# A change to a kernel

A Trainium2 kernel in raw Bass. Each change is traced through the code before it is run; then its result is given, and at the end why.

## The inputs

From the reference program:

~~~python
D_MODEL = 1024
BATCH = 1
SEQ = 512
DEPTH = 1
D_MIX = D_MODEL
D_MLSTM = D_MIX // 2
D_POOL = D_MIX - D_MLSTM
N_MLSTM_HEADS = 4
HEAD_DIM = D_MLSTM // N_MLSTM_HEADS
POOL_WINDOWS = (2, 4, 8, 16)
N_POOL_GROUPS = len(POOL_WINDOWS)
POOL_GROUP_DIM = D_POOL // N_POOL_GROUPS
N_DIRS = 2
N_GATE_COLS = N_DIRS * 2 * N_MLSTM_HEADS
D_IN_PROJ = 4 * D_MLSTM + N_GATE_COLS + D_POOL
D_FF = 4 * D_MODEL
CHUNK = 128
EPS = 1e-6
SSD_EXPAND = 2
D_INNER = SSD_EXPAND * D_MODEL
SSD_HEAD_DIM = 64
SSD_HEADS = D_INNER // SSD_HEAD_DIM
SSD_GROUPS = 4
SSD_HEADS_PER_GROUP = SSD_HEADS // SSD_GROUPS
SSD_STATE = 128
SSD_CONV = 4
SSD_CHUNK = 128
SSD_CONV_DIM = D_INNER + 2 * SSD_GROUPS * SSD_STATE
MLA_HEADS = 16
MLA_Q_LORA = 256
MLA_KV_LORA = 128
MLA_NOPE = 64
MLA_ROPE = 32
MLA_QK_DIM = MLA_NOPE + MLA_ROPE
MLA_V_DIM = 64
MLA_WIDTH = MLA_HEADS * MLA_V_DIM
ROPE_THETA = 10000.0
ATTN_Q_BLOCK = 128
D_FF_2 = 2816
FFN_CONV = 3
NORM_EPS = 1e-6
OFF_Z = D_INNER
def setup_inputs(seed=0):
    out = dict(first_inputs(seed))
    for name, value in second_inputs(seed + 1).items():
        if name != "x":
            out[name + "_2"] = value
    return out
def setup_inputs(seed=0):
    import zlib
    import numpy as np
    out = dict(_drawn_inputs(seed))
    spreads = {}
    factors = {'b_igate': 8.0,
     'g_head': 4.433,
     'norm_mix_g_2': 3.298,
     'conv_ssd_b_2': 4.123,
     'ssd_norm_g_2': 19.63,
     'q_a_norm_g_2': 8.0,
     'kv_a_norm_g_2': 8.0,
     'q_norm_g_2': 8.0,
     'k_norm_g_2': 8.0,
     'gate_b_2': 8.0,
     'norm_ffn_g_2': 11.54,
     'conv_ffn_b_2': 12.9,
     'd_skip_2': 42.096}
    for name, (base, spread) in spreads.items():
        noise = np.random.default_rng([zlib.crc32(name.encode()), seed]).standard_normal(out[name].shape)
        drawn = base * np.exp(spread * noise) if base else spread * noise
        out[name] = __import__('jax').numpy.asarray(drawn.astype(out[name].dtype))
    for name, factor in factors.items():
        out[name] = (out[name] * factor).astype(out[name].dtype)
    return out
~~~

## The kernel

This version passes the check below. Parts that the changes do not touch are left out, as marked.

~~~python
import numpy as np
import concourse.bass as bass
import concourse.mybir as mybir
P = 128
S = 512
D = 1024
KT = D // P
TOK = S // P
EPS = 1e-6
H1, DH = 4, 128
G1 = 36
WINDOWS = (2, 4, 8, 16)
SSD_H, SSD_P, SSD_G, XS_T, BC_T, TAPS = 32, 64, 4, 16, 8, 4
QH, QK, NOPE, ROPE, VD = 16, 96, 64, 32, 64
HU = 8
# ... lines 16 to 37 left out
SLAB0, SLABS, FREED, PLACE, _freed, _freed_wide = {}, {}, {}, [], 0, 2
for _name, _whole, _first, _n in PLAN:
# ... lines 40 to 42 left out
        FREED[_name], _freed_wide = _freed_wide, _freed_wide + _n
    elif _name not in OWN_BANKS:
        FREED[_name], _freed = _freed, _freed + 2 * _n
# ... lines 46 to 49 left out
for _name, _n in [("c", 8), ("b_ada", 48), ("g_mix", 8), ("gate_bias", 1), ("g_head", 4), ("pool_scale", 4),
                  ("g_ffn", 8), ("g_final", 8), ("g_mix2", 8), ("conv_w", 96), ("conv_b", 24), ("dt_bias", 1),
                  ("a_log", 1), ("d_skip", 16), ("ssd_g", 16), ("qa_g", 2), ("kva_g", 1),
# ... lines 53 to 56 left out
def build(nc, x_d, slabs_d, ada_d, cols_d, gate_w_d, pool_w_d, consts_d, inv_d, rope_d, qkg_d, out_d):
# ... lines 58 to 60 left out
    K = 1024
    def at(name, shape, dt, offset):
        return nc.alloc_sbuf_tensor_at(name, [P] + shape, dt, offset=base + offset)
# ... lines 64 to 70 left out
    Z = A + 106 * K
# ... lines 72 to 76 left out
    ident16, causal16 = mask16[:, 0, :], mask16[:, 1, :]
# ... lines 78 to 83 left out
    pick = at("pick", [32], f32r, Z + 4928)
# ... lines 85 to 95 left out
    ada_chunk = [at(f"ada_chunk_{n}", [2048], f32, place) for n, place in enumerate(ADA_AT)]
    ada_sum = [at(f"ada_sum_{n}", [2048], f32, place) for n, place in enumerate((SUM1, SUM2))]
# ... lines 98 to 129 left out
    h3_hi, h3_lo = h3[:, 0:KT, :], h3[:, KT:, :]
# ... lines 131 to 135 left out
    xdt = at("xdt", [TOK, SSD_H * SSD_P], f32, 64 * K)
    cpad = at("cpad", [2, S + 4], f32, 0)
    cacc = at("cacc", [2, S], f32, 4 * K + 256)
    sm = at("sm", [1280], f32, A + 88 * K)
    p2 = [at(f"p2_{n}", [1280], f32, off) for n, off in enumerate((A + 93 * K, A + 98 * K, 0, 5 * K))]
    drow = at("drow", [4, S], f32, A + 88 * K)
# ... lines 142 to 147 stand in the diff
    zt = at("zt", [S], f32, A + 54 * K)
    rs_g = at("rs_g", [SSD_G, S], f32, A + 97 * K)
    sq_l = at("sq_l", [3, S], f32, 8 * K + 256)
    rs_l = at("rs_l", [2, S], f32, A + 99 * K)
    ys_hi = at("ys_hi", [XS_T, S], f32r, 64 * K)
    ys_lo = at("ys_lo", [XS_T, S], f32r, A)
# ... lines 154 to 160 left out
    tt = [at(f"tt_{n}", [HU, QK], f32, place) for n, place in enumerate((A + 48 * K, A + 51 * K, 80 * K))]
    tsq = [at(f"tsq_{n}", [HU, QK], f32, place) for n, place in enumerate((12 * K, 83 * K))]
# ... lines 163 to 174 left out
    p3 = [at(f"p3_{n}", [1280], f32, place) for n, place in enumerate((80 * K, A + 48 * K))]
# ... lines 176 to 186 left out
    banks = [nc.alloc_psum_tensor(f"bank{n}", [P, S], f32) for n in range(8)]
    sems = {}
    def sem(name):
        if name not in sems:
            sems[name] = nc.alloc_semaphore(name)
        return sems[name]
    def col(name, n=0, first=0, rows=P):
        return cols[first:first + rows, bass.ds(COLS[name] + n, 1)]
# ... lines 195 to 201 left out
        def tell(self, ins, name, value):
            ins.then_inc(sem(name), 1)
            self.eng.wait_ge(sem(name), value)
    def spans(back):
        out, used = [], 0
        for j in range(TOK):
            lo, hi = (0, P * (j + 1)) if back else (P * j, S)
            out.append((j, lo, hi, used))
            used += hi - lo
        return out
    def paired(back):
        out, used = [], 0
        for j in (1, 0, 2, 3) if back else (0, 1, 3, 2):
            lo, hi = (0, P * (j + 1)) if back else (P * j, S)
            out.append((j, lo, hi, used))
            used += hi - lo
        return out
    def score_rows(back):
        return ((4, 0, 256), (3, 256, 768), (2, 768, 1280)) if back else ((2, 0, 512), (3, 512, 1024), (4, 1024, 1280))
    def diagonals(a, back):
        first, wide = (P, a[:, 2 * P:]) if back else (7 * P, a[:, 0:8 * P])
        wide = wide.rearrange("p (r c) -> p r c", r=2)
        near = a[:, first:first + 2 * P].rearrange("p (r c) -> p r c", r=2)
        far = wide[:, :, 3 * P:] if back else wide[:, :, 0:P]
        return far, near
    pool_banks, turn_banks = [banks[n] for n in (2, 3, 5, 6)], [banks[n] for n in (7, 2, 3, 5)]
    group_banks, latent_banks = [banks[n] for n in (2, 3, 4, 7)], [banks[n] for n in (5, 6)]
    def group_total(g):
        return xbc[:, XS_T + g, :]
    def group_square(pair):
        return xbc[:, XS_T + (SSD_G if pair % 4 else 0) + pair // 4, :]
    def score_place(j):
# ... lines 234 to 240 stand in the diff
    def unit_product(eng, n):
        if n % 4 == 3 and n != 11:
            eng.wait_ge(sem("tile_done"), 2 * (UQ_AT + (UKV_AT,))[min(n // 4, 2)] + 2)
        else:
            eng.wait_ge(sem("unit_done"), n + 1 - (n > 3) - (n > 7))
    def width(n):
        return UQ_COLS if n in UQ_AT else SLAB
    block = nc.Block()
    with block:
        @block.sync
        def _(sp):
# ... lines 252 to 256 left out
            for n in range(N_SLABS):
# ... lines 258 to 266 left out
                if n == SLAB0["xbc"] + 1:
                    sp.wait_ge(sem("bank_free_wide"), FREED["ff2b"] + KT)
                    sp.dma_start(spill_x, x[:]).then_inc(sem("x_spilled"), 16)
                if n >= SLOTS:
                    sp.wait_ge(sem("tile_done"), 2 * (n - SLOTS) + 2)
                if n == SLAB0["mla"] + 3:
                    sp.wait_ge(sem("p3_made"), TOK * QH)
                    sp.wait_ge(sem("x_spilled"), 16)
# ... lines 275 to 288 left out
        def _(act):
            do = Steps(act, "act_step")
            n_sq, n_root = 0, 0
            def fn(out, in_, f, **kw):
                return act.activation(out, in_, f, **kw)
            def tile_ready(name, t):
                act.wait_ge(sem("tile_done"), 2 * SLAB0[name] + t + 1)
            def free(ins, name, t):
                do.tell(ins, "bank_free", FREED[name] + t + 1)
            def weight_head(n):
# ... lines 299 to 301 left out
                do.tell(fn(w_hi[:, n % SLOTS, 0:width(n)], raw[:, n % SLOTS, 0:width(n)], ACT.Copy), "w_head", n + 1)
# ... lines 303 to 309 left out
            def root(buf, totals=None, floor=eps):
# ... lines 311 to 318 left out
                if totals is None:
                    do.tell(fn(buf[:], banks[7][:], ACT.Sqrt, bias=floor), "root_ready", n_root)
                else:
                    do.tell(fn(rs_col, banks[7][:, 0:TOK], ACT.Sqrt, bias=floor), "root_ready", n_root)
            def root_copy(n):
                act.wait_ge(sem("root_spread"), n)
                do.tell(fn(rs[:], root_bank[:], ACT.Copy), "root_copied", n - 1)
# ... lines 326 to 328 left out
            def heads(stage, shift=None, place=h_hi):
                for k in range(KT):
# ... lines 331 to 333 left out
                    if shift is None:
                        do.tell(fn(place[:, k, :], src[:], ACT.Copy), "h_head", n)
                    else:
                        do.tell(fn(place[:, k, :], src[:], ACT.Identity, bias=mod[:, shift + k:shift + k + 1]), "h_head", n)
# ... lines 338 to 408 left out
            for n in range(2 * H1):
                exponentials1(n)
                for name, t in BESIDE[n]:
                    if name == "u":
                        act.wait_ge(sem("u_zeroed"), 1)
                        tile_ready("u", t)
                        free(fn(u[:, t, PAD:PAD + S], banks[t % 2][:], ACT.Copy), "u", t)
                    elif name == "o":
                        tile_ready("o", t)
                        act.wait_ge(sem("ada_used"), 21)
                        free(fn(og[:, t, :], banks[t % 2][:], ACT.Tanh, scale=0.5), "o", t)
# ... lines 420 to 430 left out
            def pool_head(g):
                act.wait_ge(sem("pool_done"), g + 1)
                do.tell(fn(pool_hi[:, g, :], pool_banks[g][:], ACT.Copy, scale=col("pool_scale", g)), "pool_head", g + 1)
# ... lines 434 to 436 left out
            do.tell(fn(head_scale[:], head_sums[:], ACT.Sqrt, scale=1.0 / DH, bias=eps), "head_root", 1)
# ... lines 438 to 440 left out
            for head in range(H1):
                act.wait_ge(sem("head_gated"), head + 1)
                do.tell(fn(y_hi[:, head, :], (t0, t1)[head % 2][:], ACT.Copy, scale=half_gain[:, head:head + 1]), "y_head", head + 1)
# ... lines 444 to 449 left out
            for half, name in enumerate(("ff1a", "ff1b")):
                for t in range(16):
# ... lines 452 to 454 left out
                    free(fn(relu[:, t % 2, :], banks[t % 2][:], ACT.Relu), name, t)
                    if t % 2:
                        weight_head(SLAB0[name] + t // 2 + 2)
                for n in range(8):
                    weight_head(SLAB0[name.replace("1", "2")] + n + 2)
                    if name == "ff1b":
                        unscaled_head(3, n, h_hi, gain[:, n:n + 1], ("bank_free_wide", FREED["ff2b"]))
            root(rs, totals=2, floor=eps_squared)
            act.wait_ge(sem("total_used"), 3)
            do.tell(fn(rs_x_col, banks[2][:, 0:TOK], ACT.Sqrt, bias=eps), "x_root", 1)
            weight_head(SLAB0["xbc"])
            heads(3, place=h3_hi)
            root_copy(2)
            act.wait_ge(sem("bank_free"), FREED["misc"] + 2)
            for t in (2, 3):
                tile_ready("misc", t)
                free(fn(qa[:, t, :] if t < 3 else mz[:], banks[t % 2][:], ACT.Copy), "misc", t)
            weight_head(SLAB0["xbc"] + 1)
            act.wait_ge(sem("x_spilled"), 16)
            for k in range(3):
                do.tell(fn(sq_l[:, k, :], qa[:, k, :], ACT.Square), "latent_squares", k + 1)
            def latent_roots():
                act.wait_ge(sem("latent_mean"), 2)
                for n, width in enumerate((2 * P, P)):
                    do.tell(fn(rs_l[:, n, :], latent_banks[n][:], ACT.Sqrt, scale=D / width, bias=eps), "latent_root", n + 1)
            act.wait_ge(sem("dt_negabs"), 1)
            do.tell(fn(drow[0:32, 1, :], drow[0:32, 1, :], ACT.Exp), "dt_exp", 1)
            act.wait_ge(sem("dt_onep"), 1)
            do(fn(small[0:32, 1:2], col("a_log", 0, 0, 32), ACT.Exp))
            do.tell(fn(drow[0:32, 3, :], drow[0:32, 2, :], ACT.Ln), "dt_ln", 1)
            act.wait_ge(sem("cpad_zeroed"), 1)
            def conv_in(n):
# ... lines 487 to 489 left out
                do(fn(cpad[:, n % 2, TAPS - 1:TAPS - 1 + S], banks[n % 2][:], ACT.Copy))
                free(fn(cacc[:, n % 2, :], banks[n % 2][:], ACT.Identity, scale=col("conv_w", TAPS * n + TAPS - 1), bias=col("conv_b", n)),
# ... lines 492 to 498 left out
            for n in range(XS_T + BC_T):
                if n + 1 < XS_T + BC_T:
                    conv_in(n + 1)
                conv_out(n)
                if n == 5:
                    latent_roots()
                if n == 3:
# ... lines 506 to 533 stand in the diff
                    act.wait_ge(sem("square_added"), pair - pair // 4 - 1)
                do.tell(fn(group_square(pair), xbc[:, pair, :], ACT.Square), "pair_squared", pair + 1)
            for hd in range(2):
                exponentials(hd)
            for pair in range(XS_T):
                if pair + 1 < XS_T:
                    for hd in (2 * pair + 2, 2 * pair + 3):
# ... lines 541 to 547 left out
            for g in range(SSD_G):
                act.wait_ge(sem("group_mean"), g + 1)
                do.tell(fn(rs_g[:, g, :], group_banks[g][:], ACT.Sqrt, bias=eps), "group_root", g + 1)
            for t in range(16):
# ... lines 552 to 554 left out
                free(fn(mix[:, t, :] if t < 8 else gm[:, t - 8, :], banks[t % 2][:], ACT.Sigmoid, bias=col("gate_b", t)),
# ... lines 556 to 562 left out
            do.tell(fn(nope_gain[0:NOPE, :], banks[5][0:NOPE, 0:1], ACT.Copy), "gain_ready", 1)
# ... lines 564 to 566 left out
            def query_in(n):
# ... lines 568 to 571 left out
                do.tell(fn(tt[n % 2][:, :, 0:NOPE], by_head(first, NOPE), ACT.Copy), "unit_taken", n + 1)
# ... lines 573 to 580 left out
            def value_in(n):
                c, tok = n // 4 - 2, n % 4
                do.tell(fn(v2[:, tok, S * c:S * c + S], unit_banks[n % 2][1][:], ACT.Copy), "unit_taken", n + 1)
            def unit_out(n):
                queries, c, tok = n < 8, n // 4 % 2, n % 4
                act.wait_ge(sem("heads_turned"), n + 1)
                for half in range(2):
                    h0 = 8 * c + 4 * half
                    ins = fn((q2 if queries else k2)[0:QK, h0:h0 + 4, P * tok:P * tok + P],
                             turned_banks(n)[half][0:QK, :].rearrange("p (h t) -> p h t", h=4), ACT.Copy,
                             scale=nope_gain if queries else 1.0)
# ... lines 592 to 595 left out
            def unit_root(n):
                act.wait_ge(sem("unit_summed"), n + 1)
                do.tell(fn(stat[:, n % 2, 1, :], stat[:, n % 2, 0, :], ACT.Sqrt, scale=1.0 / QK, bias=eps), "unit_root", n - 7)
            for first, slab in ((0, SSD_AT[3]), (4, SSD_AT[5])):
# ... lines 600 to 609 left out
                if first:
                    act.wait_ge(sem("unit_summed"), 8)
                    do.tell(fn(q_root[:], q_sum[:], ACT.Sqrt, scale=1.0 / QK, bias=eps), "q_root", 1)
# ... lines 613 to 621 left out
            for n in range(8, 16):
# ... lines 623 to 629 left out
                if n == 14:
                    do(fn(small[:, 3:4], small[:, 0:1], ACT.Exp))
            unit_out(15)
            for step in range(QH + 1):
                if step < QH:
# ... lines 635 to 637 left out
                    for i, lo, hi, used in spans(1):
                        act.wait_ge(sem("max_made"), TOK * hd + i + 1)
                        do.tell(fn(p3[hd % 2][:, used:used + hi], banks[i][:, 0:hi], ACT.Exp,
                                   scale=q_scale[:, TOK * (hd // HU) + i, hd % HU:hd % HU + 1],
                                   bias=mx[:, hd % 2, 1, i:i + 1], accum_out=mx[:, hd % 2, 2, i:i + 1]),
# ... lines 643 to 663 left out
            act.wait_ge(sem("bank_free"), FREED["upa"] + 2)
            for name, pairs, down, rest in (("upa", range(16), "downa", 8), ("upb", range(16, UP_T), "downb", 2)):
                for pair in pairs:
                    if pair:
                        weight_head(SLAB0[name] + pair - pairs[0] + 2)
                        for m in range(2):
# ... lines 670 to 673 left out
                            free(fn(facc[:, m, :], up_banks[pair][m][:], ACT.Identity, scale=col("convf_w", TAPS_F * tile + TAPS_F - 1),
                                    bias=col("convf_b", tile)), name, t)
# ... lines 676 to 680 left out
        def _(dve):
            do = Steps(dve, "dve_step")
            n_root = 0
            def free(ins, name, t, which="bank_free"):
                do.tell(ins, which, FREED[name] + t + 1)
# ... lines 686 to 701 left out
            def add_to_x(name, gate=None, wide=False, total=0, between=None, weighted=None, unscaled=None):
                for m in range(KT):
# ... lines 704 to 708 left out
                    if gate is None:
                        ins = dve.tensor_tensor(x[:, m, :], bank[:], x[:, m, :], ALU.add)
                    else:
                        ins = dve.scalar_tensor_tensor(x[:, m, :], bank[:], mod[:, gate + m:gate + m + 1], x[:, m, :],
                                                       ALU.mult, ALU.add)
                    free(ins, name, m, "bank_free_wide" if wide else "bank_free")
                    if total:
# ... lines 716 to 720 left out
                        else:
                            do(dve.tensor_tensor(square, x[:, m, :], x[:, m, :], ALU.mult))
                            if weighted is not None:
                                ins = dve.scalar_tensor_tensor(t0[:], square, weighted[:, m:m + 1], t0[:], ALU.mult, ALU.add)
# ... lines 725 to 728 left out
                            ins = dve.tensor_tensor(acc, acc, square, ALU.add)
# ... lines 730 to 741 left out
            def add_chunk(n):
# ... lines 743 to 746 left out
                else:
                    ins = dve.scalar_tensor_tensor(acc, ada_chunk[n][:], c_act[:, n % KT:n % KT + 1], acc, ALU.mult, ALU.add)
# ... lines 749 to 759 left out
            def modulated(stage, scale, shift=None, place=(h_hi, h_lo), slab=None):
# ... lines 761 to 775 left out
                for k in range(KT):
# ... lines 777 to 780 left out
                    if shift is None:
                        ins = dve.tensor_tensor(place[1][:, k, :], src, head, ALU.subtract)
                    else:
                        ins = dve.scalar_tensor_tensor(place[1][:, k, :], src, mod[:, shift + k:shift + k + 1], head,
# ... lines 785 to 828 left out
            total, a, top = r2, li, ge
# ... lines 830 to 848 left out
            def weighted(n):
# ... lines 850 to 856 left out
                two, two_more = diagonals(place, back)
                do(dve.tensor_tensor(two, two, keep, ALU.mult))
                do.tell(dve.tensor_tensor(two_more, two_more, keep, ALU.mult), "p1_made", n + 1)
            def normalised(n):
# ... lines 861 to 864 left out
                for half in range(2):
                    sums, two = halves[half][:, :, DH:DH + 1], slice(2 * half, 2 * half + 2)
# ... lines 867 to 870 left out
                for t in range(TOK):
                    out, num, scale = hm[:, t, head, :], halves[t // 2][:, t % 2, 0:DH], den_col[:, back, t:t + 1]
                    if back:
                        ins = dve.scalar_tensor_tensor(out, num, scale, out, ALU.mult, ALU.add)
# ... lines 875 to 906 left out
            for head in range(H1):
                scale = head_scale[:, TOK * head:TOK * head + TOK].unsqueeze(2).to_broadcast([P, TOK, DH])
# ... lines 909 to 911 left out
            def head_gated(head):
# ... lines 913 to 915 left out
                do.tell(dve.scalar_tensor_tensor((t0, t1)[head % 2][:], og[:, head, :], 1.0, turn_banks[head][:], ALU.add, ALU.mult),
# ... lines 917 to 928 left out
            do(dve.memset(pick[:].bitcast(f32), 0.0))
            do(dve.tensor_copy(pick[0:32, :], ident[0:32, 0:32]))
            do(dve.tensor_copy(pick[32:64, :], ident[32:64, 32:64]))
            do(dve.tensor_copy(mask16_made[:, 0, :], ident))
            do(dve.tensor_copy(mask16_made[:, 1, :], causal))
            do.tell(dve.tensor_copy(mask16[:], mask16_made[:]), "mask_made", 1)
# ... lines 935 to 938 left out
            add_to_x("out", GT1, total=1, between=last_third)
# ... lines 940 to 943 left out
            do(dve.tensor_scalar(square_gain, square_gain, EPS, None, ALU.add))
            for half, (up, down) in enumerate((("ff1a", "ff2a"), ("ff1b", "ff2b"))):
                for t in range(16):
                    dve.wait_ge(sem("bank_free"), FREED[up] + t + 1)
# ... lines 948 to 952 left out
                add_to_x(down, GT2, wide=True, total=2 * half, weighted=square_gain if half else None,
                         unscaled=(3, h_hi, h_lo, lambda m: twice[:, m:m + 1]) if half else None)
            modulated(3, lambda k: twice[:, k:k + 1], place=(h3_hi, h3_lo), slab=SLAB0["misc"])
            def first_tiles(name, places):
                dve.wait_ge(sem("tile_done"), 2 * SLAB0[name] + 2)
                dve.wait_ge(sem("root_copied"), n_root - 2)
                for t in range(2):
                    free(dve.tensor_tensor(places[t], first_banks[t][:], rs[:], ALU.mult), name, t)
            first_tiles("misc", [qa[:, t, :] for t in range(2)])
            weight_tail(SLAB0["xbc"] + 1)
            dve.wait_ge(sem("bank_free"), FREED["misc"] + 4)
            d0, d1, d2, d3 = (drow[0:32, n, :] for n in range(4))
            do(dve.tensor_scalar(d0, mz[0:32, :], col("dt_bias", 0, 0, 32), None, ALU.add))
            do.tell(dve.scalar_tensor_tensor(d1, d0, -1.0, d0, ALU.mult, ALU.min), "dt_negabs", 1)
            dve.wait_ge(sem("dt_exp"), 1)
            do.tell(dve.tensor_scalar(d2, d1, 1.0, None, ALU.add), "dt_onep", 1)
            do(dve.scalar_tensor_tensor(d1, d2, -1.0, d1, ALU.add, ALU.subtract))
# ... lines 970 to 973 left out
            do(dve.scalar_tensor_tensor(d0, d0, 0.0, d3, ALU.max, ALU.add))
            do(dve.tensor_scalar(d1, d0, small[0:32, 1:2], -1.0, ALU.mult, ALU.mult))
            do(dve.memset(d2, 1.0))
            do(dve.tensor_tensor_scan(acum[0:32, :], d2, d1, 0.0, ALU.mult, ALU.add))
            dve.wait_ge(sem("acum_zeroed"), 1)
            do(dve.tensor_copy(acum_parts[0:32, :], acum[0:32, :]))
            do(dve.tensor_tensor(acum_parts[32:64, :], acum[0:32, :], acum_parts[0:32, :].bitcast(f32), ALU.subtract))
            do.tell(dve.tensor_scalar(d3, acum[0:32, :], -1.0, None, ALU.mult), "dt_rows", 1)
            def latent(n, first, last):
                dve.wait_ge(sem("latent_root"), n + 1)
                do(dve.reciprocal(rs_l[:, n, :], rs_l[:, n, :]))
                for k in range(first, last):
                    do(dve.scalar_tensor_tensor(qa[:, k, :], qa[:, k, :], col("qa_g", k), rs_l[:, n, :], ALU.mult, ALU.mult))
            def dt_weighted(n):
                quad, tok = n // 4, n % 4
                dve.wait_ge(sem("xs_turned"), n + 1)
                scale = dt_col[:, tok, 8 * quad:8 * quad + 8].unsqueeze(2).to_broadcast([P, 8, SSD_P])
                do.tell(dve.tensor_tensor(xdt[:, tok, S * quad:S * quad + S].rearrange("p (h e) -> p h e", h=8),
                                          banks[2 + n % 2][:].rearrange("p (h e) -> p h e", h=8), scale, ALU.mult),
                        "xdt_made", n + 1)
            for n in range(XS_T + BC_T):
                dve.wait_ge(sem("bank_free"), FREED["xbc"] + n + 1)
                acc, pad = cacc[:, n % 2, :], cpad[:, n % 2, :]
                for tap in range(TAPS - 1):
                    ins = dve.scalar_tensor_tensor(acc, pad[:, tap:tap + S], col("conv_w", TAPS * n + tap), acc,
                                                   ALU.mult, ALU.add)
# ... lines 1000 to 1007 left out
                if n == 13:
                    latent(1, 2, 3)
                if n == 5:
                    dve.wait_ge(sem("dt_col_ready"), 1)
                if n % 2 and 5 <= n < 21:
                    for unit in (n - 5, n - 4):
# ... lines 1014 to 1024 stand in the diff
                    dve.wait_ge(sem("pair_squared"), pair + 1)
                    total = group_total(pair // 4)
                    do.tell(dve.tensor_tensor(total, total, group_square(pair), ALU.add), "square_added", pair - pair // 4)
            do.tell(dve.memset(mean[:], 1.0 / (4 * P)), "mean_set", 1)
            def masked_scores(g):
                for j, lo, hi, used in sorted(paired(0), key=lambda block_row: block_row[0] != 2):
                    bank, first = score_place(j)
                    dve.wait_ge(sem("s2_done"), 2 * g + (1 if j == 2 else 2))
                    ins = dve.tensor_copy(sm[:, used:used + hi - lo], banks[bank][:, first:first + hi - lo])
# ... lines 1034 to 1037 left out
                two, two_more = diagonals(sm, 0)
                keep = keep_up.unsqueeze(1).to_broadcast([P, 2, P])
                do(dve.tensor_tensor(two, two, keep, ALU.mult))
                do(dve.tensor_tensor(two_more, two_more, keep, ALU.mult))
            def weighted_scores(hd):
                dve.wait_ge(sem("e2_made"), hd + 1)
                do.tell(dve.tensor_tensor(p2[hd % 4][:], p2[hd % 4][:], sm[:], ALU.mult), "p2_made", hd + 1)
# ... lines 1045 to 1063 left out
            for g in range(SSD_G):
                dve.wait_ge(sem("group_root"), g + 1)
                do(dve.reciprocal(rs_g[:, g, :], rs_g[:, g, :]))
                for k in range(4 * g, 4 * g + 4):
                    do(dve.scalar_tensor_tensor(zt[:], xbc[:, k, :], col("ssd_g", k), rs_g[:, g, :], ALU.mult, ALU.mult))
                    do.tell(split(ys_hi[:, k, :], ys_lo[:, k, :], zt[:]), "ys_split", k + 1)
# ... lines 1070 to 1077 left out
            def gains(keys):
                return (qk_g[:, keys, first:first + half].unsqueeze(1).to_broadcast([P, TOK, half]) for first in (NOPE, NOPE + half))
# ... lines 1080 to 1082 left out
            for keys, table in ((1, k_rope), (0, q_rope)):
# ... lines 1084 to 1088 left out
                if keys:
# ... lines 1090 to 1092 left out
                    do(dve.tensor_reduce(k_sum, squared, AX.X, ALU.add))
# ... lines 1094 to 1096 left out
                    do(dve.tensor_tensor(kr_col[:], table[:, 0, :, :], table[:, 1, :, :], ALU.add))
            def mixed_ssd(m):
                dve.wait_ge(sem("tile_done"), 2 * SSD_AT[m] + 2)
                do.tell(dve.tensor_tensor(mix[:, m, :], mix[:, m, :], banks[2 + m % 2][:], ALU.mult), "bank_free_wide",
                        FREED["ssd_a"] + m + 1)
            def unit_sums(n):
                tok = n % 4
                dve.wait_ge(sem("unit_squared"), n + 1)
                if n < 8:
                    do.tell(dve.tensor_reduce(q_sum[:, n, :], tsq[0][:], AX.X, ALU.add), "unit_summed", n + 1)
                else:
                    do(dve.tensor_reduce(stat[:, n % 2, 0, :], tsq[n % 2][:, :, 0:NOPE], AX.X, ALU.add))
                    do.tell(dve.tensor_scalar(stat[:, n % 2, 0, :], stat[:, n % 2, 0, :], k_sum[:, tok:tok + 1], None, ALU.add),
                            "unit_summed", n + 1)
            def keys_scaled(n):
                tok, scale, place = n % 4, stat[:, n % 2, 2, :], tt[(n - 8) % 3]
                dve.wait_ge(sem("unit_root"), n - 7)
                do(dve.reciprocal(scale, stat[:, n % 2, 1, :]))
                dve.wait_ge(sem("heads_turned"), 8 if n < 11 else n - 2)
                do(dve.tensor_tensor(place[:, :, 0:NOPE], unit_banks[n % 2][0][:].rearrange("p (h e) -> p h e", h=HU),
                                     scale.unsqueeze(2).to_broadcast([P, HU, NOPE]), ALU.mult))
                do.tell(dve.tensor_tensor(place[:, :, NOPE:QK], kr_col[:, tok, :].unsqueeze(1).to_broadcast([P, HU, ROPE]),
                                          scale.unsqueeze(2).to_broadcast([P, HU, ROPE]), ALU.mult), "heads_scaled", n + 1)
# ... lines 1120 to 1158 left out
            def maxima(hd):
                for i, lo, hi, used in spans(1):
                    dve.wait_ge(sem("s3_done"), TOK * hd + i + 1)
                    top, bias = (mx[:, hd % 2, n, i:i + 1] for n in range(2))
# ... lines 1163 to 1200 left out
            for up, pairs in (("upa", range(16)), ("upb", range(16, UP_T))):
                for pair in pairs:
# ... lines 1203 to 1205 left out
                    for m in range(2):
                        dve.wait_ge(sem("bank_free"), FREED[up] + 2 * place + m + 1)
# ... lines 1208 to 1212 left out
                        for tap in range(TAPS_F - 1):
                            ins = dve.scalar_tensor_tensor(acc, pad[:, tap:tap + S], col("convf_w", TAPS_F * tile + tap),
# ... lines 1215 to 1231 left out
        def _(pool):
# ... lines 1233 to 1238 left out
            for g, size in enumerate(WINDOWS):
                pool.wait_ge(sem("bank_free"), FREED["u"] + g + 1)
# ... lines 1241 to 1251 left out
            pool.wait_ge(sem("x_spilled"), 16)
            pool.wait_ge(sem("h_scaled"), 3 * KT)
            do.tell(pool.memset(cpad[:], 0.0), "cpad_zeroed", 1)
            for hd in range(QH):
                for i, lo, hi, used in spans(1):
                    if i % 2 == 0:
                        pool.wait_ge(sem("totals_inverted"), 2 * hd + i // 2 + 1)
                    part, total = p3[hd % 2][:, used:used + hi], mx[:, hd % 2, 2, i:i + 1]
                    pool.tensor_scalar(part, part, total, 1.0, ALU.mult, ALU.mult).then_inc(sem("p3_scaled"), 1)
        @block.tensor
        def _(pe):
            n_sq = 0
            def three(out, w, a, start, stop):
                pe.matmul(out, w[0], a[0], start=start, stop=False)
                pe.matmul(out, w[0], a[1], start=False, stop=False)
                return pe.matmul(out, w[1], a[0], start=False, stop=stop)
            def weights(slab, tile, n=1):
                part = slice(P * tile, P * (tile + n))
                return w_hi[:, slab % SLOTS, part], w_lo[:, slab % SLOTS, part]
            def product(name, hi, lo, kt=KT, slabs=None, stage=None, between=None, made=None):
                wide = name in WIDE
                bank0, which = (2, "bank_free_wide") if wide else (0, "bank_free")
                for n in range(SLABS[name]) if slabs is None else slabs:
# ... lines 1275 to 1277 left out
                    pe.wait_ge(sem("w_split"), slab + 1)
                    if n == 0 and stage is not None:
                        if FREED[name]:
                            pe.wait_ge(sem("bank_free"), FREED[name])
# ... lines 1282 to 1289 left out
                    for m in range(1 if wide else 2):
                        t = n if wide else 2 * n + m
                        if FREED[name] + t > 1:
                            pe.wait_ge(sem(which), FREED[name] + t - 1)
# ... lines 1294 to 1317 left out
            def product_from_unscaled(name, u, h, stage, totals):
                slab = SLAB0[name]
                pe.wait_ge(sem("w_split"), slab + 1)
# ... lines 1321 to 1329 left out
                pe.wait_ge(sem("w_split"), slab + 2)
                pe.wait_ge(sem("bank_free"), FREED[name])
# ... lines 1332 to 1357 left out
            def tile(name, t):
                slab, m = SLAB0[name] + t // 2, t % 2
                pe.wait_ge(sem("w_split"), slab + 1)
                pe.wait_ge(sem("bank_free"), FREED[name] + t - 1)
# ... lines 1362 to 1364 left out
            def value_tile(name, m):
                slab = SLAB0[name]
                pe.wait_ge(sem("w_split"), slab + 1)
                pe.wait_ge(sem("bank_free"), FREED[name] + m - 1)
# ... lines 1369 to 1384 left out
            pe.wait_ge(sem("w_split"), 1)
# ... lines 1386 to 1435 left out
            pe.wait_ge(sem("bank_free"), FREED["v_0"] + 2)
            broadcast(0)
            pass_scores(0)
            for n in range(2 * H1):
# ... lines 1440 to 1447 left out
                if n + 1 < 2 * H1:
                    if n + 1 == 4:
                        pe.wait_ge(sem("bank_free"), FREED["k_1"] + 2)
# ... lines 1451 to 1469 left out
            for n in range(4):
                slab = SLAB0["out"] + n
                pe.wait_ge(sem("w_split"), slab + 1)
# ... lines 1473 to 1476 left out
                if n == 0:
                    pe.wait_ge(sem("bank_free"), FREED["out"])
                    for k in (4, 5, 6, 7, 0, 1, 2, 3):
                        (hi, lo), at_k = mixed(k)
                        pe.wait_ge(sem("pool_split" if k >= 4 else "y_split"), at_k + 1)
                        for m in range(2):
                            last = three(banks[m][:], weights(slab, KT * m + k), (hi[:, at_k, :], lo[:, at_k, :]), k == 4, k == 3)
# ... lines 1484 to 1490 left out
                for m in range(2):
                    pe.wait_ge(sem("bank_free"), FREED["out"] + 2 * n + m - 1)
                    for k in range(KT):
                        (hi, lo), at_k = mixed(k)
                        last = three(banks[m][:], weights(slab, KT * m + k), (hi[:, at_k, :], lo[:, at_k, :]), k == 0, k == KT - 1)
# ... lines 1496 to 1506 left out
            product_from_unscaled("misc", (h_hi, h_lo), (h3_hi, h3_lo), 3, two_totals)
            def latent_means():
                pe.wait_ge(sem("latent_squares"), 3)
                for n, tiles in enumerate(((0, 1), (2,))):
# ... lines 1511 to 1521 left out
            for slab in range(SLABS["xbc"]):
                product("xbc", h3_hi, h3_lo, slabs=(slab,), between=latent_means)
# ... lines 1524 to 1528 left out
                        pe.transpose(banks[4][:, P + 32 * t:P + 32 * t + 32], drow[0:32, 0, tok], ident[0:32, 0:32])
                        last = pe.transpose(banks[7][:, P * t:P * t + P], mz[:, tok], ident)
                    last.then_inc(sem("dt_turned"), 1)
                if 2 <= slab < 10:
                    for unit in (2 * slab - 4, 2 * slab - 3):
                        turn_inputs(unit)
# ... lines 1535 to 1546 stand in the diff
                    if g == 0 and j == 0:
                        pe.wait_ge(sem("bank_free"), FREED["xbc"] + XS_T + BC_T)
                    if g and j == 2:
                        pe.wait_ge(sem("ys_made"), 4 * g - 1)
                    elif g and j == 0:
                        pe.wait_ge(sem("s2_taken"), 2 * g)
                    bank, first = score_place(j)
                    last = pe.matmul(banks[bank][:, first:first + hi - lo], xbc[:, XS_T + g, P * j:P * j + P],
                                     xbc[:, XS_T + SSD_G + g, lo:hi], start=True, stop=True)
                    if j >= 2:
                        last.then_inc(sem("s2_done"), 1)
# ... lines 1558 to 1587 stand in the diff
                    group_scores(pair // 4 + 1)
                pair_values(pair)
                if pair + 2 < XS_T:
                    for hd in (2 * pair + 4, 2 * pair + 5):
                        running_sums(hd)
            pe.wait_ge(sem("mean_set"), 1)
# ... lines 1594 to 1600 left out
            pe.wait_ge(sem("bank_free"), FREED["gates"])
            product("gates", h3_hi, h3_lo, between=last_means)
# ... lines 1603 to 1606 left out
            def unit(n):
# ... lines 1608 to 1610 left out
                pe.wait_ge(sem("w_split"), slab + 1)
                pe.wait_ge(sem("qn_made"), 3 if queries else 1)
                if n == 0:
                    pe.wait_ge(sem("bank_free"), FREED["gates"] + 16)
# ... lines 1615 to 1624 left out
                for half, (lo, hi) in enumerate(((0, NOPE), (NOPE, wide))):
                    for k in range(kt):
                        kk = k if queries else 2
                        last = three(unit_banks[n % 2][half][:, 0:HU * (hi - lo)], (qn_hi[:, kk, tok], qn_lo[:, kk, tok]),
# ... lines 1629 to 1633 left out
            def turn_heads(n):
# ... lines 1635 to 1637 left out
                if n == 9:
                    pe.wait_ge(sem("bank_free_wide"), FREED["ssd_a"] + 8)
# ... lines 1640 to 1645 left out
            for t in range(8):
                pe.wait_ge(sem("w_split"), SSD_AT[t] + 1)
                pe.wait_ge(sem("bank_free_wide"), FREED["ssd_a"] + t - 1)
                if t == 1:
                    gain_turn()
                for k in range(16):
                    if t == 0:
                        pe.wait_ge(sem("ys_split"), k + 1)
                    last = three(banks[2 + t % 2][:], weights(SSD_AT[t], k), (ys_hi[:, k, :], ys_lo[:, k, :]), k == 0, k == 15)
# ... lines 1655 to 1669 left out
            def scores(hd):
                for i, lo, hi, used in spans(1):
# ... lines 1672 to 1674 left out
                    pe.matmul(banks[i][:, P * i:hi], ident16, causal16, start=False, stop=True)\
                      .then_inc(sem("s3_done"), 1)
            def turn_probabilities(hd):
                if hd:
                    pe.wait_ge(sem("pt_made"), hd)
                for i, lo, hi, used in spans(1):
                    pe.wait_ge(sem("p3_scaled"), TOK * hd + i + 1)
                    for j in range(i + 1):
                        bank, first = ((4, 0), (5, 0), (6, 0), (5, 384))[j]
                        last = pe.transpose(banks[bank][:, first + P * (i - j):first + P * (i - j) + P],
                                            p3[hd % 2][:, used + P * j:used + P * j + P], ident)
# ... lines 1686 to 1696 left out
            pe.wait_ge(sem("mask_made"), 1)
# ... lines 1698 to 1713 left out
            for t in range(4, 2 * SLABS["upa"]):
                slab, m = SLAB0["upa"] + t // 2, t % 2
                pe.wait_ge(sem("w_split"), slab + 1)
                if t >= 6:
                    pe.wait_ge(sem("bank_free"), FREED["upa"] + t - 5)
# ... lines 1719 to 1782 left out
               "d_skip": tiles(np.repeat(one["d_skip_2"], SSD_P)), "ssd_g": tiles(one["ssd_norm_g_2"]),
# ... lines 1784 to 1788 left out
    at = np.arange(P)
# ... lines 1790 to 1808 left out
~~~

## The check

Each version is built for the chip and then run in the instruction-level simulator with its race detector on. The run must end, and the outputs must be finite and agree with the reference within bounds. A version can fail by a data race, a semaphore race, a deadlock, NaN or inf, wrong values, a read of memory that it has not written, or a refusal by the build. The simulator fills memory that was never written with NaN and refuses most reads of bytes that still belong to an earlier tile. The race detector takes semaphore waits and drains, with what follows from them, as order. Queue order serves between TensorE's matmuls and transposes, except in the row-tile case below; on another engine it does not order a compute instruction's write after an earlier compute instruction's read, whatever the distance. It also counts as data races, when nothing orders them, two engines on one PSUM bank and 32-partition quadrant, reads included; two matmuls from different row tiles of one tiling mode into one bank and quadrant; and two Pool instructions in which different Q7 cores both read or both write the same 16 partitions, the cores being counted from each operand's start partition. A wait on an engine's compute instruction covers its earlier compute instructions. Most reads of SBUF or PSUM bytes last written under another tensor's name are refused, padding included.

## Change 1, to the kernel above

~~~diff
--- before.py
+++ after.py
@@ -142,6 +142,7 @@
     acum = at("acum", [S], f32, A + 97 * K)
     acum_parts = at("acum_parts", [S], f32r, A + 103 * K)
     nac_col = at("nac_col", [TOK, SSD_H], f32, A + 105 * K)
+    acum_col = at("acum_col", [TOK, SSD_H], f32, 15 * K)
     dt_col = at("dt_col", [TOK, SSD_H], f32, A + 105 * K + 512)
     rope = at("rope", [2, TOK, ROPE // 2], f32, A + 105 * K)
     qk_g = at("qk_g", [2, QK], f32, A + 104 * K)
@@ -234,7 +235,7 @@
         return ((1, 0), (2, 0), (6, 0), (2, 384))[j]
     first_banks, root_bank = [banks[n] for n in (4, 5)], banks[6]
     up_banks = [(first_banks, banks[0:2], banks[6:8])[n % 3] for n in range(SLABS["upa"])] + [banks[0:2]] * SLABS["upb"]
-    near_banks, far_banks = [banks[n] for n in (5, 7)], [banks[n] for n in (3, 4)]
+    sum_banks, z_banks, value_banks = [banks[n] for n in (3, 4)], [banks[n] for n in (0, 5)], [banks[n] for n in (6, 7)]
     unit_banks = [(banks[0], banks[1]), (banks[4], banks[5])]
     def turned_banks(n):
         return banks[6:8] if n < 8 or n % 2 == 0 else banks[2:4]
@@ -506,28 +507,33 @@
                     act.wait_ge(sem("dt_turned"), 1)
                     for first, place in ((0, nac_col), (P, dt_col)):
                         do(fn(place[:], banks[4][:, first:first + P].rearrange("p (t g) -> p t g", t=TOK), ACT.Copy))
+                    act.wait_ge(sem("x_spilled"), 16)
+                    do(fn(acum_col[:], banks[4][:, 0:P].rearrange("p (t g) -> p t g", t=TOK), ACT.Copy, scale=-1.0))
                     do.tell(fn(kr_col[:], banks[7][:].rearrange("p (t g) -> p t g", t=TOK)[:, :, 64:64 + ROPE], ACT.Copy),
                             "dt_col_ready", 1)
             def half_tanh(pair):
                 act.wait_ge(sem("tile_done"), 2 * SLAB0["z"] + pair + 1)
                 if pair:
                     act.wait_ge(sem("z_used"), pair)
-                do.tell(fn(zt[:], banks[0][:], ACT.Tanh, scale=0.5), "z_tanh", pair + 1)
+                do.tell(fn(zt[:], z_banks[pair % 2][:], ACT.Tanh, scale=0.5), "z_tanh", pair + 1)
             def exponentials(hd):
                 act.wait_ge(sem("bc2_done"), hd + 1)
-                e2, shift = p2[hd % 4], nac_col[:, :, hd:hd + 1]
+                e2, total = p2[hd % 4], sum_banks[hd % 2]
                 if hd == 2:
                     act.wait_ge(sem("x_spilled"), 16)
-                for nth, (j, lo, hi, used) in enumerate(paired(0)):
-                    if hd >= 4:
-                        act.wait_ge(sem("pv2_done"), TOK * (hd // 2 - 2) + nth + 1)
-                    do(fn(e2[:, used:used + P], near_banks[hd % 2][:, lo:lo + P], ACT.Exp, bias=shift[:, j, :]))
+                if hd >= 4:
+                    act.wait_ge(sem("pv2_done"), TOK * (hd // 2 - 1))
+                for j, lo, hi, used in paired(0):
+                    do(fn(e2[:, used:used + P], total[:, lo:lo + P], ACT.Relu, scale=-1.0, bias=acum_col[:, j, hd:hd + 1]))
                     if j < TOK - 1:
-                        ins = fn(e2[:, used + P:used + hi - lo], far_banks[hd % 2][:, lo + P:hi], ACT.Exp, bias=shift[:, j, :])
-                        if nth < TOK - 1:
+                        ins = fn(e2[:, used + P:used + hi - lo], total[:, lo + P:hi], ACT.Exp, bias=nac_col[:, j, hd:hd + 1])
+                        if j < TOK - 2:
                             do(ins)
                         else:
-                            do.tell(ins, "e2_made", hd + 1)
+                            do.tell(ins, "row_used", hd + 1)
+                two, two_more = diagonals(e2, 0)
+                do(fn(two, two, ACT.Exp, scale=-1.0))
+                do.tell(fn(two_more, two_more, ACT.Exp, scale=-1.0), "e2_made", hd + 1)
             def pair_square(pair):
                 act.wait_ge(sem("z_used"), pair + 1)
                 if pair % 4 >= 2:
@@ -1014,11 +1020,11 @@
                         dt_weighted(unit)
             def gate(pair):
                 dve.wait_ge(sem("z_tanh"), pair + 1)
-                free(dve.scalar_tensor_tensor(zt[:], zt[:], 1.0, banks[0][:], ALU.add, ALU.mult), "z", pair)
+                free(dve.scalar_tensor_tensor(zt[:], zt[:], 1.0, z_banks[pair % 2][:], ALU.add, ALU.mult), "z", pair)
             def gated_pair(pair):
                 y = xbc[:, pair, :]
                 dve.wait_ge(sem("pv2_done"), TOK * (pair + 1))
-                do.tell(dve.scalar_tensor_tensor(y, y, col("d_skip", pair), banks[6][:], ALU.mult, ALU.add), "ys_made", pair + 1)
+                do.tell(dve.scalar_tensor_tensor(y, y, col("d_skip", pair), value_banks[pair % 2][:], ALU.mult, ALU.add), "ys_made", pair + 1)
                 do.tell(dve.scalar_tensor_tensor(y, zt[:], 0.5, y, ALU.mult, ALU.mult), "z_used", pair + 1)
             def add_square(pair):
                 if pair % 4:
@@ -1535,12 +1541,9 @@
             pe.wait_ge(sem("xdt_made"), TOK * 4)
             def running_sums(hd):
                 if hd >= 2:
-                    pe.wait_ge(sem("e2_made"), hd - 1)
-                picked, near = pick[:, hd:hd + 1].to_broadcast([P, P]), near_banks[hd % 2]
-                pe.matmul(far_banks[hd % 2][:, P:S], picked, acum_parts[:, P:S], start=True, stop=True)
-                pe.matmul(near[:], picked, acum_parts[:], start=True, stop=False)
-                pe.matmul(near[:].rearrange("p (j t) -> p j t", j=TOK), causal16, ident16.unsqueeze(1).to_broadcast([P, TOK, P]),
-                          start=False, stop=True).then_inc(sem("bc2_done"), 1)
+                    pe.wait_ge(sem("row_used"), hd - 1)
+                pe.matmul(sum_banks[hd % 2][:], pick[:, hd:hd + 1].to_broadcast([P, P]), acum_parts[:], start=True, stop=True)\
+                  .then_inc(sem("bc2_done"), 1)
             def group_scores(g):
                 pe.wait_ge(sem("xbc_ready"), XS_T + SSD_G + g + 1)
                 for j, lo, hi, used in sorted(spans(0), key=lambda block_row: block_row[0] != 2):
@@ -1558,30 +1561,29 @@
             def z_tile(pair):
                 slab, m = SLAB0["z"] + pair // 2, pair % 2
                 pe.wait_ge(sem("w_split"), slab + 1)
-                if pair:
-                    pe.wait_ge(sem("bank_free"), FREED["z"] + pair)
+                if pair >= 2:
+                    pe.wait_ge(sem("bank_free"), FREED["z"] + pair - 1)
                 for k in range(KT):
-                    last = three(banks[0][:], weights(slab, KT * m + k), (h3_hi[:, k, :], h3_lo[:, k, :]), k == 0, k == KT - 1)
+                    last = three(z_banks[pair % 2][:], weights(slab, KT * m + k), (h3_hi[:, k, :], h3_lo[:, k, :]), k == 0, k == KT - 1)
                 last.then_inc(sem("tile_done"), 1)
             def pair_values(pair):
                 pe.wait_ge(sem("p2_made"), 2 * pair + 2)
-                if pair:
-                    pe.wait_ge(sem("ys_made"), pair)
+                if pair >= 2:
+                    pe.wait_ge(sem("ys_made"), pair - 1)
                 pe.wait_ge(sem("s2_taken"), 2 * min((pair + 1) // 4, SSD_G - 1) + 1)
                 for nth, (j, lo, hi, used) in enumerate(paired(0)):
                     for half in range(2):
                         hd = 2 * pair + half
-                        last = pe.matmul(banks[6][64 * half:64 * half + 64, lo:hi],
+                        last = pe.matmul(value_banks[pair % 2][64 * half:64 * half + 64, lo:hi],
                                          xdt[:, j, SSD_P * hd:SSD_P * hd + SSD_P], p2[hd % 4][:, used:used + hi - lo],
                                          start=nth == 0, stop=nth == TOK - 1)
                     last.then_inc(sem("pv2_done"), 1)
-            group_scores(0)
-            pe.wait_ge(sem("mask_made"), 1)
             for hd in range(2):
                 running_sums(hd)
             for pair in range(XS_T):
                 z_tile(pair)
                 if pair == 0:
+                    group_scores(0)
                     for hd in (2, 3):
                         running_sums(hd)
                 if pair % 4 == 3 and pair + 1 < XS_T:
~~~

### Trace

1. Hunks, in order.
   - `acum_col` is a new [4, 32] f32 tile of 512 bytes at 15K.
   - `near_banks`/`far_banks` (5, 7 / 3, 4) become `sum_banks` 3, 4, `z_banks` 0, 5 and `value_banks` 6, 7.
   - ACT fills `acum_col` from bank 4 at conv step n = 3. `half_tanh` reads `z_banks`. `exponentials` uses Relu, then Exp, with a new semaphore `row_used` and one `pv2_done` wait ahead of all rows.
   - DVE: `gate` and `gated_pair` use the new banks.
   - PE: `running_sums` is one matmul waiting on `row_used`. `z_tile` and `pair_values` wait one pair later. `group_scores(0)` moves behind `z_tile(0)`. The `mask_made` wait ahead of the loop goes.

2. `acum_col` at 15K: who else holds 15360..15872?
   `cpad` ends at 4128, `cacc` at 8K+256, `sq_l` at 14K+256, `p2[3]` at 10K, and `tsq[0]` spans 12K..15K. The spill reads x through 16K, and the added `act.wait_ge(sem("x_spilled"), 16)` precedes the write. That semaphore was already awaited on ACT before `latent_squares`, so no new blocking arises. Tiles in the left-out declarations cannot be checked. Its writer is ACT and its reader is ACT through the `do` steps, so the bytes are written under this name before `exponentials(0)`.

3. Is the arithmetic right?
   `d3` is -acum, and `nac_col` takes bank 4 columns 0..127, so `scale=-1.0` gives +acum in `acum_col`. On a diagonal block, Relu(-A_t + A_j) then Exp with scale -1 gives exp(A_t - A_j) for t >= j, since acum falls. For t < j it gives 1, and the masked `sm` multiplies that by zero.
   `diagonals(e2, 0)` covers columns 0..128, 512..640, 896..1024 and 1024..1152. `paired(0)` starts j = 0, 1, 3, 2 at 0, 512, 896 and 1024, so the four diagonal blocks match exactly. The far parts already hold Exp and are not touched twice. `bias` is a [P, 1] f32 slice, and ScalarE may read PSUM, so the operands are legal.

4. `row_used`: does it come after every read of the sum bank?
   The order is 0, 1, 3, 2. Rows j = 0 and 1 take `do(ins)`, j = 3 has only the Relu, and j = 2 is last and tells `row_used` at hd + 1. `running_sums(2)` waits for 1 (hd 0, bank 3). `running_sums(31)` waits for 30, which means hd 29, bank 4. This closes.

5. `p2` reuse: hd = 4 waits `TOK * (4 // 2 - 1)` = 4, all of pair 0, which read p2[0] and p2[1]. hd = 30 waits 56, meaning pairs 0 to 13; p2[2] was last read by pair 13. PE needs nothing from hd 4 for pair 0, so no cycle forms.

6. `value_banks` against the scores, which put j = 2 in bank 6.
   At pair 3, `group_scores(1)` waits `ys_made` >= 3, so pair 2, the last in bank 6, has been read. `pair_values(3)` goes to bank 7. `pair_values(4)` waits `ys_made` >= 3 and `s2_taken` >= 3, so the j = 2 copy is out before bank 6 is written. At pair 7 the wait is 7, with pair 6 read. Pair 15 ends in bank 7, which `group_banks[3]` later uses. A mean over group 3 needs pair 15's square, which follows its `ys_made` on DVE, though the wait itself is in left-out lines.

7. First uses of the other banks.
   - Banks 3 and 4: `pe.wait_ge(sem("xdt_made"), TOK * 4)` covers DVE's last read of bank 3. DVE waited `dt_col_ready` at n == 5, which follows the added bank 4 read.
   - Bank 5 for `z_tile(1)`, which has no `bank_free` wait: the previous user shown is the latent mean. DVE's `latent(1, 2, 3)` at n == 13 waited `latent_root` 2 before `xdt_made` reached 16. Closed.
   - Bank 7 for pair 1: the `kr_col` copy tells `dt_col_ready`. Closed.
   - `mask_made`: `running_sums` no longer reads the masks, and line 1686 waits for it again. `pick` and `acum_parts` precede `xdt_made` on DVE.

8. Bank 0 for `z_tile(0)`: who orders it after the convolution's reads?
   In `conv_in(22)`, ACT reads `banks[0]` twice, ending in the free that takes `bank_free` to FREED["xbc"] + 23. In the passing order, `group_scores(0)` ran first and carried `if g == 0 and j == 0: pe.wait_ge(sem("bank_free"), FREED["xbc"] + XS_T + BC_T)`, that is, +24. Now `z_tile(0)` comes before that call, and its own wait is under `if pair >= 2`.
   The waits left before the write:
   - xbc tile 23 waited for +22, so only tiles 0 to 21 were freed.
   - `xdt_made` 16 comes from units 14 and 15, told at DVE n = 19, after a wait for +20.
   - `running_sums(0)` and `running_sums(1)` wait for nothing.
   - `w_split` of the first z slab remains.

9. Does `w_split` close it?
   Xbc has 24 tiles in 12 slabs, and slabs 0 and 1 are split before the loop. By the ff1 pattern (`if t % 2: weight_head(SLAB0[name] + t // 2 + 2)`), the first z slab is split at tile 21. The calls for xbc lie in left-out lines: the end of `conv_in` or `conv_out` on ACT, and 1000 to 1007 on DVE.
   DVE's turn at n = 21 has waited only for +22. If the head is made in `conv_in(21)`, it precedes `conv_in(22)` on ACT and orders nothing after it. If it is made in `conv_out(21)`, it follows `conv_in(22)`, and waiting on it would cover the reads. The printed lines do not decide this. No printed wait orders the bank 0 write after ACT's reads.
   The Trainium skill's PSUM page says a TensorE write and a ScalarE read on the same bank and quadrant at once raise a collision.

10. Later z tiles: pair 2 waits FREED["z"] + 1, so pair 0's gate has finished with bank 0. Pair 15 waits +14, so pair 13 has left bank 5. `zt` is still guarded by `z_used`. Only the first bank 0 write is open.

11. Deadlock check: `z_tile(0)` needs no result of the scores. `exponentials(0)` and `exponentials(1)` need only `bc2_done`, issued ahead of it. `group_scores(0)` still precedes `pair_values(0)`. No cycle appears.

12. Weighing: arithmetic, counts and slot reuse hold. The fault is the +24 wait that moved behind the bank 0 write it had been covering, which leaves ACT's `conv_in(22)` read and PE's `z_tile(0)` unordered on every printed path. A left-out weight-head placement could still cover it. A data race on PSUM bank 0 is the forecast.

Verdict before the run: it fails with a data race (chance of passing: 36 in 100).

### Result

The version failed with a data race.

~~~text
PsumBankConflict: PSUM bank conflict (core 0): PE WRITE(bank0) and the earlier Activation READ(bank0) both use PSUM bank 0, partitions 0-31, and nothing orders them: the earlier instruction is Activation instruction #315 and engine PE is only synchronized with Activation instructions through #312.
Prior Instruction I-1462 : ACT Activation wait:S[act_step]>=53 out=[dt.float32@cacc_135_set:[[1024, 128], [1, 512]]] in=[dt.float32@bank0_set:[[512, 128], [1, 512]], dt.float32@cols_54_set+215:[[454, 128], [1, 1]], dt.float32@cols_54_set+188:[[454, 128], [1, 1]], 0] func=ActivationFunctionType.Identity  update:S[bank_free]++1
Current Instruction I-10831 :  PE Matmult wait:S[w_split]>=61 out=[dt.float32@bank0_set:[[512, 128], [1, 512]]] in=[dt.float32r@h3_128_set:[[8192, 128], [1, 512]], dt.float32r@w_hi_52_set:[[6144, 128], [1, 128]]] start_tensor_calc=True stop_tensor_calc=False tile_size=(128, 128) tile_position=(0, 0) 
~~~

## Trying a fix

Step 8 found it. Activation #315 is the Identity read of `bank0`; the PE write, a Matmult waiting for `w_split` 61, is synchronized only through #312. The repair gives `z_tile(0)` its own wait for FREED["xbc"] + XS_T + BC_T, keeping the scores behind it.

~~~diff
--- before.py
+++ after.py
@@ -1564,4 +1564,6 @@
                 if pair >= 2:
                     pe.wait_ge(sem("bank_free"), FREED["z"] + pair - 1)
+                elif pair == 0:
+                    pe.wait_ge(sem("bank_free"), FREED["xbc"] + XS_T + BC_T)
                 for k in range(KT):
                     last = three(z_banks[pair % 2][:], weights(slab, KT * m + k), (h3_hi[:, k, :], h3_lo[:, k, :]), k == 0, k == KT - 1)
~~~

The count of 24 covers `conv_in(22)` and `conv_in(23)`, whose matmuls PE issued earlier, so the wait adds no cycle. The increment of `gate(0)` follows `z_tile(0)`, hence also the counted increments, and cannot race with this wait or the later one in `group_scores(0)`. What remains is a fault that the early stop hid, likeliest another owner of the bytes of `acum_col` at 15K in a left-out declaration. The other bank handovers hold as printed, so a pass is favoured. Chance of passing: 80 in 100.

The patched version passed the check.

The run confirms that the wait in `z_tile(0)` orders the bank 0 write and that the check finds no further fault behind it; it was not run on a chip. The race is cured, with one count more than needed: +23 already covers `conv_in(22)`, while +24 also waits for tile 23 in bank 1, which this write does not touch. The forecast's "The other bank handovers hold as printed" rests partly on left-out lines, such as those around the group means.

## Why change 1 failed

A PSUM bank's next writer on another engine, if it shares a 32-partition quadrant with the last reader, needs a wait that covers that reader. Before the change the wait inside `group_scores(0)` gave that order to `z_tile(0)`, which had none of its own for pair 0.

A chip would be exposed too: by the Trainium skill's PSUM page, TensorE and ScalarE on one bank and quadrant at once raise `PSUM_COLLISION`. Whether the two overlap there is not known.

The trace in hindsight. The forecast was right, and step 8 decided it. One detail is false: step 7 puts the later `mask_made` wait at line 1686, but by the printed markers lines 1686 to 1696 are left out and the wait is line 1697. Its conclusion about the masks does not depend on the number. Step 9 left open whether the first z slab's weight head covers the reads, since that rests on left-out lines. The message settles the doubt: the write's own wait on `w_split` did not carry PE as far as the Identity read. Step 2 rested on unprinted placements; the patched version keeps `acum_col` at 15K and passes.

To carry over. When a call is moved behind another on the same queue, list every semaphore wait inside it and check which accesses of the overtaking call relied on them, especially the first PSUM write that has no wait of its own.
